# A change to a kernel

A Trainium2 kernel in raw Bass. Each change is traced through the code before it is run; then its result is given, and at the end why.

## The inputs

From the reference program:

~~~python
D_MODEL = 1024
BATCH = 1
SEQ = 512
DEPTH = 2
HEAD_DIM = 64
N_HEADS = D_MODEL // HEAD_DIM
BRANCH_WIDTH = N_HEADS * HEAD_DIM
N_MIXERS = 2
DILATED_PAIRS = ((128, 1), (512, 4), (2048, 16))
N_DIL_GROUPS = len(DILATED_PAIRS)
T5_BUCKETS = 32
T5_MAX_DISTANCE = 1024
GRID_W = 64
NA_ROWS = 8
NA_COLS = 16
NA_COL_BLOCK = 16
NA_SLAB = NA_COL_BLOCK + NA_COLS
RMS_EPS = 1e-6
NEG_INF = -1e30
N_A_LAYERS = (DEPTH + N_MIXERS - 1) // N_MIXERS
N_B_LAYERS = DEPTH // N_MIXERS
A_IN_COLS = N_DIL_GROUPS * 3 * BRANCH_WIDTH + BRANCH_WIDTH
B_IN_COLS = 4 * BRANCH_WIDTH
DEPTH_2 = 1
RWKV_HEADS = 8
RWKV_HEAD_DIM = 64
RWKV_WIDTH = RWKV_HEADS * RWKV_HEAD_DIM
DECAY_LORA = 64
ICLR_LORA = 64
GN_EPS = 64e-5
ATT_HEADS = 8
ATT_HEAD_DIM = 64
ATT_WIDTH = ATT_HEADS * ATT_HEAD_DIM
KV_LATENT = 128
IDX_HEADS = 8
IDX_HEAD_DIM = 64
TOPK_MAX = 256
Q_BLOCK = 128
NUM_BUCKETS = 32
MAX_DISTANCE = 128
NORM_EPS = 1e-6
N_SHIFT = 3 * RWKV_WIDTH + DECAY_LORA + ICLR_LORA
def setup_inputs(seed=0):
    out = dict(first_inputs(seed))
    for name, value in second_inputs(seed + 1).items():
        if name != "x":
            out[name + "_2"] = value
    return out
def setup_inputs(seed=0):
    import zlib
    import numpy as np
    out = dict(_drawn_inputs(seed))
    spreads = {}
    factors = {'norm_gain': 8.0,
     'a_q_gain': 8.0,
     'a_k_gain': 8.0,
     't5_bias': 8.0,
     'b_q_gain': 8.0,
     'b_k_gain': 8.0,
     'b_rpb': 7.016,
     'ada_b_2': 5.012,
     'norm_g_2': 4.584,
     'w2_2': 7.31,
     'a0_2': 2.811,
     'k_k_2': 49.984,
     'k_a_2': 4.95,
     'lnx_g_2': 64.0,
     'lnx_b_2': 200.0,
     'kv_norm_g_2': 24.944,
     'w_uk_2': 3.067,
     'rel_bias_2': 42.914,
     'w0_2': 3.783}
    for name, (base, spread) in spreads.items():
        noise = np.random.default_rng([zlib.crc32(name.encode()), seed]).standard_normal(out[name].shape)
        drawn = base * np.exp(spread * noise) if base else spread * noise
        out[name] = __import__('jax').numpy.asarray(drawn.astype(out[name].dtype))
    for name, factor in factors.items():
        out[name] = (out[name] * factor).astype(out[name].dtype)
    return out
~~~

## The kernel

This version passes the check below. Parts that the changes do not touch are left out, as marked.

~~~python
from contextlib import ExitStack
import numpy as np
import concourse.bass as bass
from concourse import mybir
F32 = mybir.dt.float32
F32R = mybir.dt.float32r
ALU = mybir.AluOpType
ACT = mybir.ActivationFunctionType
P = 128
SEQ = 512
D = 1024
KT = D // P
HEADS = 16
HD = 64
PAIRS = HEADS // 2
EPS = 1e-6
MODS = 3 * KT
ADA_SLOTS = 3
BH = 3
NEG = -1e30
HUGE = 3e38
LN_EXP_SET = "natural_log_exp_and_others"
T5_BUCKETS = 32
REL = 256
# ... lines 25 to 32 left out
CH = 64
NCH = SEQ // CH
LEVELS = 6
CONST_COLS = {}
def shape_constants():
# ... lines 38 to 43 left out
    segs = []
    for blk, k0, n in ((0, 0, 256), (1, 0, 384), (3, 256, 256)):
# ... lines 46 to 63 left out
    for group in (general, parts):
        at = 0
# ... lines 66 to 69 left out
    def buckets_a(rel):
        half, exact = T5_BUCKETS // 2, T5_BUCKETS // 4
# ... lines 72 to 106 left out
    T.held = []
    nc.all_engine_barrier()
def col(tile, k):
    return tile[:, k:k + 1]
def stage_in(nc, T, I):
    with ExitStack() as ctx:
        sb = lambda n, s: ctx.enter_context(nc.sbuf_tensor(n, s, F32))
        sem = lambda n: T.sem(n)
# ... lines 115 to 134 left out
        at = {8 * REL: REL}
        with nc.Block() as block:
# ... lines 137 to 186 left out
            def _(act):
# ... lines 188 to 192 left out
                for i in range(2):
                    half = slice(i * D // 2, (i + 1) * D // 2)
# ... lines 195 to 210 left out
                nc.scalar.activation(T.rn[:, :], ps_ss[:, :], ACT.Ln, scale=1.0 / D, bias=T.eps[:, 0:1]).then_inc(s_ln, 1)
                act.wait_ge(s_ln, 1)
                nc.scalar.activation(T.rn[:, :], T.rn[:, :], ACT.Exp, scale=-0.5).then_inc(s_ln, 1)
# ... lines 214 to 224 left out
def add_square(nc, dve, T, sq, squared, added, k):
# ... lines 226 to 228 left out
    nc.vector.tensor_tensor(T.rn[:, :], T.rn[:, :], sq[:, k % 2, :], ALU.add).then_inc(added, 1)
def split_product(nc, out, lh, ll, rh, rl, first, last):
    nc.tensor.matmul(out, lh, rl, start=first, stop=False)
    nc.tensor.matmul(out, ll, rh, start=False, stop=False)
    return nc.tensor.matmul(out, lh, rh, start=False, stop=last)
def attention_layer(nc, T, I, L):
    G = L.groups
    NQK = 2 * G
    GATE = NQK
    UNITS = NQK + 1 + (2 if L.turn_v else 4)
    NR = NQK + (2 if L.turn_v else 1)
    VB = 0 if L.turn_v else G
    RING = L.ring
# ... lines 242 to 248 stand in the diff
    w_out = I[L.w_out][0].rearrange("(k p) n -> p k n", p=P)
    X, Y, HH, HL = L.x, L.y, T.HH, T.HL
    N_RING = NR * PAIRS + KT
    order = [("ring", n) for n in range(RING)]
    feed = {}
    for p in range(PAIRS):
        for u in range(UNITS):
# ... lines 256 to 265 left out
    place = {b: n for n, b in enumerate(order)}
    def wait_slot_free(eng, b):
        if b[0] == "v":
            if b[1]:
                eng.wait_ge(s_proj, UNITS * b[1])
        elif b[1] >= RING:
            p, u = divmod(b[1] - RING, NR)
            if p < PAIRS:
                eng.wait_ge(s_proj, UNITS * p + u + 1)
            else:
                eng.wait_ge(s_op, b[1] - RING - NR * PAIRS + 1)
    def slot_of(b):
        return RING + b[2] if b[0] == "v" else b[1] % RING
    def block_src(b):
        if b[0] == "v":
            c0 = L.w_cols(NR + b[2], b[1])
            return w_in[:, :, c0:c0 + P]
        p, i = divmod(b[1], NR)
        if p < PAIRS:
            return w_in[:, :, L.w_cols(i, p):L.w_cols(i, p) + P]
        m = b[1] - NR * PAIRS
        return w_out[:, :, m * P:(m + 1) * P]
    with ExitStack() as ctx:
        sb = lambda n, s: ctx.enter_context(nc.sbuf_tensor(f"{name}_{n}", s, F32))
        pb = lambda n, s: ctx.enter_context(nc.psum_tensor(f"{name}_{n}", s, F32))
        rb = lambda n, s: ctx.enter_context(nc.sbuf_tensor(f"{name}_{n}", s, F32R))
        sem = lambda n: T.sem(f"{name}_{n}")
        raw = sb("w_raw", [P, RAW, KT, P])
        wh, wl = rb("w_high", [P, RING + VB, KT, P]), rb("w_low", [P, RING + VB, KT, P])
        qk = sb("qk", [P, 2, NQK, SEQ])
        vt = sb("v", [P, 2, 4, VW])
        gate = sb("gate", [P, 2, SEQ])
        sq = sb("sq", [P, 2, SEQ])
        sqh, sql = rb("sq_high", [P, SEQ]), rb("sq_low", [P, SEQ])
        gtmp = sq[:, 0, :]
        rn = sb("rn", [P, SEQ])
# ... lines 302 to 309 stand in the diff
        total = sb("total", [P, 2])
        inv = sb("inv", [P, 2])
        if L.turn_v:
            vfm = sb("v_feature_major", [P, SEQ])
        if L.masked:
            raw_bias = sb("raw_bias", [P, BH, L.raw_cols])
# ... lines 316 to 318 left out
            ada_w = sb("ada_w", [P, ADA_SLOTS, D])
            ada_sum = sb("ada_sum", [P, 3, D])
            s_as = sem("ada_summed")
            cvec, cact, adab = sb("cvec", [P, KT]), sb("cact", [P, KT]), sb("adab", [P, MODS])
            ps_mod = pb("mod", [P, 512])
# ... lines 324 to 332 stand in the diff
        s_wh, s_wl = sem("w_high"), sem("w_low")
        s_hh, s_yh = sem("h_high"), sem("y_high")
        s_yl = sem("y_low")
        s_bias = [sem(f"bias{i}") for i in range(BH)]
        s_bm = sem("bias_masked")
        s_nsq, s_nss, s_nln, s_nr, s_ht, s_h = sem("nsq"), sem("nss"), sem("nln"), sem("nr"), sem("ht"), sem("h")
        s_g, s_acc = sem("gains_ready"), sem("squares_added")
        s_proj, s_pf = sem("projected"), sem("proj_free")
# ... lines 341 to 351 stand in the diff
        @block.sync
        def _(sp):
            def load(n):
# ... lines 355 to 357 left out
            with nc.allow_non_contiguous_dma(reason="per-feature gains, once"):
                for half in range(2):
                    for n, (src, gi) in enumerate(L.gain_src):
                        sp.dma_start(gains[half * HD:(half + 1) * HD, n:n + 1], src(gi)).then_inc(s_small, 16)
            if L.masked:
                sp.dma_start(T.band[:, :], I["k_band"]).then_inc(s_band, 16)
                with nc.allow_non_contiguous_dma(reason="per-feature vectors, once"):
                    for dst, src, k in ((cvec, I["c_2"][0], KT), (adab, I["ada_b_2"][0], MODS)):
# ... lines 366 to 370 left out
        def _(pe):
            def sum_squares(p, u):
                n = NQK * p + u
# ... lines 374 to 378 left out
            def project(p, u):
                n = UNITS * p + u
                if n >= 2:
                    pe.wait_ge(s_pf, n - 1)
                out = ps_proj[:, n % 2, :]
                if u < NR:
                    b = ("ring", NR * p + u)
                    pe.wait_ge(s_wl, place[b] + 1)
                    i = slot_of(b)
                    for k in range(KT):
                        if n == 0:
                            pe.wait_ge(s_h, k + 1)
                        mm = split_product(nc, out, wh[:, i, k, :], wl[:, i, k, :], HH[:, k, :], HL[:, k, :], k == 0,
                                           k == KT - 1)
                        if k == 3 and 1 <= u <= NQK:
                            sum_squares(p, u - 1)
                elif L.turn_v:
                    pe.wait_ge(s_pf, UNITS * p + NQK + 2)
                    for c in range(4):
                        mm = nc.tensor.transpose(out[:, c * P:(c + 1) * P], vfm[:, c * P:(c + 1) * P], T.ident)
                else:
                    c = u - GATE - 1
                    if c == 0:
                        pe.wait_ge(s_wl, place["v", p, G - 1] + 1)
                    cs = slice(c * P, (c + 1) * P)
                    for k in range(KT):
                        mm = split_product(nc, out[:, 0:VW].rearrange("p (g n) -> p g n", g=G),
# ... lines 406 to 457 stand in the diff
                if k == 0:
                    pe.wait_ge(s_wl, place[b] + 1)
                    if m == 0:
                        pe.wait_ge(s_pf, UNITS * PAIRS)
# ... lines 462 to 469 left out
            def early_out(k):
                for m in range(EARLY):
                    out_product(m, k)
            def modulate(n):
                if n == 0:
                    pe.wait_ge(s_as, MODS)
                mm = nc.tensor.matmul(ps_mod[:, n:n + 1], ada_sum[:, n // KT, n % KT * P:(n % KT + 1) * P],
                                      T.ones[:, 0:1], start=True, stop=True)
                if n == MODS - 1:
# ... lines 479 to 502 stand in the diff
                if m >= EARLY:
                    for k in range(KT):
                        out_product(m, k)
            pe.wait_ge(s_ln, NQK * PAIRS)
# ... lines 507 to 509 left out
        def _(act):
            nc.scalar.preload_act_table_set(LN_EXP_SET)
            def load_bias(head):
                act.dma_start((raw_bias if L.masked else bias)[:, head % BH, :], L.bias_ap(head))\
                    .then_inc(s_bias[head % BH], 16)
# ... lines 515 to 520 left out
            for k in range(KT):
                act.wait_ge(s_ht, k + 1)
                nc.scalar.activation(HH[:, k, :], logits[:, k % 2, 0:SEQ], ACT.Copy).then_inc(s_hh, 1)
# ... lines 524 to 527 left out
            for head in range(BH):
                load_bias(head)
            def inv_norm(p, u):
                n = NQK * p + u
                act.wait_ge(s_ss, n + 1)
                if n:
                    act.wait_ge(s_pf, UNITS * p + u if u else UNITS * (p - 1) + NQK)
                nc.scalar.activation(rn[:, :], ps_ss[:, :], ACT.Ln, scale=1.0 / HD, bias=T.eps[:, 0:1]).then_inc(s_ln, 1)
                act.wait_ge(s_ln, n + 1)
                nc.scalar.activation(rn[:, :], rn[:, :], ACT.Exp, scale=-0.5).then_inc(s_r, 1)
            def after_projection(p, u):
                act.wait_ge(s_proj, UNITS * p + u + 1)
                if u < NQK:
                    n = NQK * p + u
                    if n >= 2:
                        act.wait_ge(s_sql, n - 1)
                    if p and u == 0:
                        act.wait_ge(s_pf, UNITS * (p - 1) + GATE + 1)
                    nc.scalar.activation(sq[:, u % 2, :], ps_proj[:, (UNITS * p + u) % 2, :], ACT.Square).then_inc(s_sq, 1)
                    act.wait_ge(s_sq, n + 1)
                    if n:
                        act.wait_ge(s_ss, n)
                    nc.scalar.activation(sqh[:, :], sq[:, u % 2, :], ACT.Copy).then_inc(s_sqh, 1)
                if u == GATE:
                    if p:
                        act.wait_ge(s_pf, UNITS * (p - 1) + GATE + 1)
                    act.wait_ge(s_sql, NQK * p + NQK - 1)
# ... lines 555 to 583 stand in the diff
            if L.masked:
                act.wait_ge(s_cin, 32)
                nc.scalar.activation(cact[:, :], cvec[:, :], ACT.Exp, scale=-1.0).then_inc(s_ce, 1)
            for u in range(UNITS):
                if 1 <= u <= NQK:
                    inv_norm(0, u - 1)
                after_projection(0, u)
# ... lines 591 to 611 stand in the diff
                    split_high(order[first_free + m])
                act.wait_ge(s_xn, m + 1)
                if m == 0:
                    act.wait_ge(s_pf, UNITS * PAIRS)
# ... lines 616 to 619 left out
            nc.scalar.activation(T.rn[:, :], ps_ss[:, :], ACT.Ln, scale=1.0 / D, bias=T.eps[:, 0:1]).then_inc(s_nln, 1)
            act.wait_ge(s_nln, 1)
            nc.scalar.activation(T.rn[:, :], T.rn[:, :], ACT.Exp, scale=-0.5).then_inc(s_nr, 1)
        @block.gpsimd
        def _(pool):
# ... lines 625 to 629 left out
            def mask(head):
                pool.wait_ge(s_bias[head % BH], 16 * (head // BH + 1))
                if head >= BH:
                    q, h = divmod(head - BH, 2)
                    pool.wait_ge(s_l2, SLOTS * q + SLOTS - 1 + h)
                for c0, w, r0, m0 in L.mask_plan:
                    nc.gpsimd.tensor_tensor(bias[:, head % BH, c0:c0 + w], raw_bias[:, head % BH, r0:r0 + w],
                                            T.band[:, m0:m0 + w], ALU.add).then_inc(s_bm, 1)
# ... lines 638 to 665 left out
        def _(dve):
            def h_low(k):
                dve.wait_ge(s_hh, k + 1)
                nc.vector.tensor_tensor(HL[:, k, :], logits[:, k % 2, 0:SEQ], HH[:, k, :], ALU.subtract).then_inc(s_h, 1)
# ... lines 670 to 677 left out
            dve.wait_ge(s_small, 16 * 2 * NQK)
            for n in range(0, NQK, 2):
                nc.vector.tensor_scalar(col(gains, n), col(gains, n), HD ** -0.5, None, ALU.mult).then_inc(s_g, 1)
            dve.wait_ge(s_g, G)
            def take(p, u):
                n = UNITS * p + u
                src = ps_proj[:, n % 2, :]
                d = p % 2
                if u < NQK:
                    dve.wait_ge(s_r, NQK * p + u + 1)
                    if u % 2 == 0:
                        out = qk[:, d, u, :].rearrange("p (r j) -> p r j", j=P)[:, :, ::-1]
                        v = lambda x: x.rearrange("p (r j) -> p r j", j=P)
                        nc.vector.scalar_tensor_tensor(out=out, in0=v(src), scalar=col(gains, u), in1=v(rn[:, :]),
                                                       op0=ALU.mult, op1=ALU.mult).then_inc(s_pf, 1)
                    else:
                        nc.vector.scalar_tensor_tensor(out=qk[:, d, u, :], in0=src, scalar=col(gains, u), in1=rn[:, :],
                                                       op0=ALU.mult, op1=ALU.mult).then_inc(s_pf, 1)
                elif u == GATE:
                    dve.wait_ge(s_ge, p + 1)
                    nc.vector.tensor_scalar(gtmp, gtmp, 1.0, None, ALU.add).then_inc(s_gs, 1)
                    dve.wait_ge(s_gs, 2 * p + 1)
                    nc.vector.reciprocal(gtmp, gtmp).then_inc(s_gs, 1)
                    dve.wait_ge(s_gs, 2 * p + 2)
                    nc.vector.tensor_tensor(gate[:, d, :], src, gtmp, ALU.mult).then_inc(s_pf, 1)
                elif L.turn_v:
                    dve.wait_ge(s_proj, n + 1)
                    out = vfm[:, :] if u == GATE + 1 else vt[:, d, :, :].rearrange("p c n -> p (c n)")
                    nc.vector.tensor_copy(out, src).then_inc(s_pf, 1)
# ... lines 707 to 714 stand in the diff
                else:
                    dve.wait_ge(s_bias[head % BH], 16 * (head // BH + 1))
                dve.wait_ge(s_S, A + 1)
# ... lines 718 to 759 stand in the diff
                nc.vector.tensor_scalar(cact[:, :], cact[:, :], 1.0, None, ALU.add).then_inc(s_c, 1)
                dve.wait_ge(s_c, 1)
                nc.vector.reciprocal(cact[:, :], cact[:, :]).then_inc(s_c, 1)
                dve.wait_ge(s_c, 2)
# ... lines 764 to 789 stand in the diff
                        dve.wait_ge(s_c, 3)
                        nc.vector.tensor_scalar(into, rows, col(cact, 0), None, ALU.mult).then_inc(s_as, 1)
                    else:
                        dve.wait_ge(s_as, n - 2)
                        nc.vector.scalar_tensor_tensor(out=into, in0=rows, scalar=col(cact, n // 3), in1=into,
                                                       op0=ALU.mult, op1=ALU.add).then_inc(s_as, 1)
            if L.masked:
                dve.wait_ge(s_mod, 1)
                nc.vector.tensor_tensor(T.mod[:, :], ps_mod[:, 0:MODS], adab[:, :], ALU.add)
            for m in range(KT):
                dve.wait_ge(s_op, m + 1)
                out, i0, i1 = L.reorder(L.x_out[:, m, :], ps_proj[:, m % 2, :], X[:, m, :])
                nc.vector.tensor_tensor(out, i0, i1, ALU.add).then_inc(s_xn, 1)
# ... lines 803 to 805 left out
def layer_a(T, I):
    L = Space()
    L.name, L.index, L.groups = "a", 0, 3
# ... lines 809 to 815 stand in the diff
    L.gain_src = [((lambda g: I["a_q_gain"][0, g].rearrange("(d o) -> d o", o=1)) if t == 0 else
                   (lambda g: I["a_k_gain"][0, g].rearrange("(d o) -> d o", o=1)), g)
                  for g in range(3) for t in range(2)]
# ... lines 819 to 826 stand in the diff
    def reorder(out, psum, x):
        o = out.rearrange("p (j c r) -> p c r j", j=16, c=4, r=8)
        v = lambda a: a.rearrange("p (c r j) -> p c r j", c=4, r=8, j=16)
        return o, v(psum), v(x)
    L.reorder = reorder
    return L
def layer_b(T, I):
    L = Space()
    L.name, L.index, L.groups = "b", 1, 1
# ... lines 836 to 853 stand in the diff
                                  ap=[[8, 16], [B_Y * 8, 8], [1, 384]])
    def reorder(out, psum, x):
# ... lines 856 to 858 left out
    L.reorder = reorder
    return L
class Ring:
    def __init__(self, nc, T, name, tile, blocks):
# ... lines 863 to 865 left out
        for n, pieces in enumerate(blocks):
# ... lines 867 to 873 left out
    def at(self, n):
# ... lines 875 to 877 left out
C_COLS = dict(pr=0, pk=512, pv=1024, wdad=1536, za=1664, q=2176, ckv=2688, zb=2816, qi=3328, ki=3840, wi=3904,
# ... lines 879 to 883 left out
def modulated_projections(nc, T, I):
    X, HH, HL = T.X0, T.HH, T.HL
    with ExitStack() as ctx:
        sb = lambda n, s: ctx.enter_context(nc.sbuf_tensor(f"m_{n}", s, F32))
        pb = lambda n, s: ctx.enter_context(nc.psum_tensor(f"m_{n}", s, F32))
        sem = lambda n: T.sem(f"m_{n}")
# ... lines 890 to 913 left out
        for kind in ("ckv", "ki", "qi"):
            n = 4 if kind == "qi" else 1
            for j in range(n):
                plan.append((kind, TILE0[kind] + j))
                c0 = C_COLS[kind] + j * P
# ... lines 919 to 1040 left out
def sparse_attention(nc, T, I):
# ... lines 1042 to 1045 left out
    with ExitStack() as ctx:
        sb = lambda n, s: ctx.enter_context(nc.sbuf_tensor(f"s_{n}", s, F32))
        pb = lambda n, s: ctx.enter_context(nc.psum_tensor(f"s_{n}", s, F32))
        sem = lambda n: T.sem(f"s_{n}")
        wuk, wuv = sb("wuk", [P, 512]), sb("wuv", [P, 512])
        rb = lambda n, s: ctx.enter_context(nc.sbuf_tensor(f"s_{n}", s, F32R))
        kt, vt = sb("kt", [P, 4, SEQ]), sb("vt", [P, 4, 512])
# ... lines 1053 to 1058 left out
        now, before = sb("now", [P, 2, SEQ]), T.Y[:, 2:4, :]
# ... lines 1060 to 1062 left out
        logits, probs, pt = sb("logits", [P, 2, SEQ]), sb("probs", [P, 2, SEQ]), sb("pt", [P, 4, P])
        relu = probs
        peak, total, inv = sb("peak", [P, 2]), sb("total", [P, 2]), sb("inv", [P, 2])
        ytok = T.rn[:, 0:2 * P].rearrange("p (n t) -> p n t", t=P)
        ps_p = pb("proj", [P, 2, 512])
        ps_s = pb("scores", [P, 2, 512])
        ps_a = ps_s
        ps_pt = pb("turned", [P, 512])
        ps_o, ps_y = pb("o", [P, 512]), pb("y", [P, 512])
# ... lines 1072 to 1076 left out
        s_S, s_l, s_exp, s_T, s_pt, s_O, s_rc, s_o, s_YT, s_y = (
            sem(n) for n in ("scores", "logits", "probs", "turned", "pt", "o", "inv", "o_kept", "y_turned", "y_kept"))
# ... lines 1079 to 1095 left out
        def _(sp):
            def load(u):
                c0 = plan[u][2]
# ... lines 1099 to 1112 left out
        def _(pe):
# ... lines 1114 to 1139 left out
            for n, (i, h) in enumerate(index):
                w = (i + 1) * P
                hp = slice(h % 2 * HD, (h % 2 + 1) * HD)
# ... lines 1143 to 1150 left out
            for g in range(NUN + 4):
                if g < NUN:
                    i, h = units[g]
                    hp = slice(h % 2 * HD, (h % 2 + 1) * HD)
# ... lines 1155 to 1187 left out
        def _(act):
# ... lines 1189 to 1198 left out
            def take(u):
                kind, tile, _ = plan[u]
                src = ps_p[:, u % 2, :]
                act.wait_ge(s_proj, u + 1)
                if kind == "q":
                    v = lambda a: a.rearrange("p (r j) -> p r j", j=P)
                    nc.scalar.activation(v(T.tile(tile))[:, :, ::-1], v(src), ACT.Copy, scale=HD ** -0.5).then_inc(s_pt_k, 1)
                else:
                    n = u - 4
                    if n == 0:
                        act.wait_ge(s_onemu, 1)
                        act.wait_ge(s_zero, 1)
                    if n >= 2:
                        act.wait_ge(s_mix, n - 1)
                    nc.scalar.activation(now[:, n % 2, :], src, ACT.Copy, scale=col(one_mu, tile))
                    nc.scalar.activation(before[:, n % 2, 1:SEQ], src[:, 0:SEQ - 1], ACT.Copy,
                                         scale=col(mu, tile)).then_inc(s_pt_k, 1)
                if u + SPLIT < NU:
                    split_high(u + SPLIT)
# ... lines 1218 to 1227 left out
            for g in range(NUN + 1):
                if g < NUN:
# ... lines 1230 to 1234 left out
                    nc.scalar.activation(probs[:, g % 2, 0:w], logits[:, g % 2, 0:w], ACT.Exp, scale=-1.0,
                                         bias=col(peak, g % 2), accum_out=col(total, g % 2)).then_inc(s_exp, 1)
# ... lines 1237 to 1280 left out
        def _(dve):
# ... lines 1282 to 1335 left out
            at = 0
# ... lines 1337 to 1356 left out
def recurrent(nc, T, I):
# ... lines 1358 to 1361 left out
    STEPS = [("mt", "v"), ("nt", "v"), ("pq", "v"), ("at", "s"), ("bt", "s"), ("kt", "s"), ("vt", "s"), ("m0", "v")]
# ... lines 1363 to 1369 left out
    BANKS = 4
    with ExitStack() as ctx:
        sb = lambda n, s: ctx.enter_context(nc.sbuf_tensor(f"r_{n}", s, F32))
        pb = lambda n, s: ctx.enter_context(nc.psum_tensor(f"r_{n}", s, F32))
        sem = lambda n: T.sem(f"r_{n}")
        bd = {n: sb("bd_" + n, [P, NCH, P]) for n in ("a", "b", "k", "bh", "kh", "v")}
        mt, nt, X, XT, Z, vt = (sb(n, [P, NCH, P]) for n in ("mt", "nt", "x", "xt", "z", "vt"))
        qt = sb("qt", [P, NCH, CH])
        xat, gg, bt, kc = (sb(n, [P, 2, NCH, P]) for n in ("xat", "gg", "bt", "kc"))
        ptm = sb("pt", [P, 2, NCH, CH])
# ... lines 1380 to 1389 left out
        T.before, T.upto, T.pairs = part("before"), part("upto"), part("pairs")
        T.levels = part("levels").rearrange("p (n t) -> p n t", t=P)
# ... lines 1392 to 1437 left out
        def _(pe):
# ... lines 1439 to 1458 left out
            def matrices(p, i, half):
                name = STEPS[i][0]
                n = step_no(p, name, half)
                bank = ps_m[n % BANKS]
# ... lines 1463 to 1580 left out
        def _(pool):
# ... lines 1582 to 1602 left out
            def prepare(p):
                g = nc.gpsimd
                carry = lambda c: hkeep(p - 2, c) if p >= 2 else None
                ch = lambda x: x[:, :].rearrange("p (c n) -> p c n", n=CH)
# ... lines 1607 to 1662 left out
        def _(act):
# ... lines 1664 to 1699 left out
            def take(p, i, half):
                name, e = STEPS[i]
                if e != "s":
                    return
                n = step_no(p, name, half)
                bank = ps_m[n % BANKS]
                d, cs = p % 2, slice(4 * half, 4 * half + 4)
                act.wait_ge(s_m, n + 1)
                dst = {"at": xat, "bt": bt, "kt": kc, "nv": gg, "kv": kc, "gg": gg, "xa": xat}.get(name)
                if name == "at" and half == 0 and p >= 2:
                    act.wait_ge(s_ym, NCH * (p - 1))
                if name == "vt":
                    out, src = vt[:, cs, :], bank[:, :, :]
                elif name == "qv":
                    out, src = T.Y[:, p, 4 * half * CH:4 * (half + 1) * CH].rearrange("p (c n) -> p c n", n=CH), bank[:, :, 0:CH]
                else:
                    out, src = dst[:, d, cs, :], bank[:, :, :]
                nc.scalar.activation(out, src, ACT.Copy).then_inc(s_take["s"], 1)
# ... lines 1718 to 1728 left out
            for p in range(NP):
                act.wait_ge(s_gn, NP + p + 1)
                nc.scalar.activation(t[p][:, :], ps_m[p].rearrange("p a b -> p (a b)"), ACT.Ln, scale=1.0 / HD,
                                     bias=geps[:, 0:1]).then_inc(s_gs, 1)
# ... lines 1733 to 1735 left out
        def _(dve):
# ... lines 1737 to 1760 left out
            def take(p, i, half):
# ... lines 1762 to 1765 left out
                bank = ps_m[n % BANKS]
# ... lines 1767 to 1841 left out
def merge(nc, T, I, out):
    X, HH, HL, Y = T.X0, T.HH, T.HL, T.Y
    BANKS = 6
    SPLIT = 3
    with ExitStack() as ctx:
        sb = lambda n, s: ctx.enter_context(nc.sbuf_tensor(f"f_{n}", s, F32))
        pb = lambda n, s: ctx.enter_context(nc.psum_tensor(f"f_{n}", s, F32))
        sem = lambda n: T.sem(f"f_{n}")
# ... lines 1850 to 1864 left out
        s_proj, s_exp, s_step, s_take = sem("projected"), sem("exp"), sem("step"), sem("taken")
        s_y, s_m = sem("gated"), sem("merged")
# ... lines 1867 to 1869 left out
        s_sq, s_ss, s_ln, s_r, s_o, s_turn, s_tok = (
# ... lines 1871 to 1880 left out
        for j in range(8):
            c0 = (C_COLS["za"] + j * P) if j < 4 else (C_COLS["zb"] + (j - 4) * P)
# ... lines 1883 to 1909 left out
        def _(pe):
# ... lines 1911 to 1925 left out
            for n in range(8):
                r, half = n // 2, n % 2
# ... lines 1928 to 2052 left out
def build(nc, I, out):
# ... lines 2054 to 2056 left out
    with ExitStack() as ctx:
        sb = lambda n, s: ctx.enter_context(nc.sbuf_tensor(n, s, F32))
        T = Space()
        T.held = []
        def sem(name):
            T.held.append(nc.alloc_semaphore(name=name))
            return T.held[-1]
        T.sem = sem
        T.stored = nc.alloc_semaphore(name="stored")
        T.consts = sb("consts", [P, CONST_COLS["all"][1]])
        part = lambda n: T.consts[:, CONST_COLS[n][0]:CONST_COLS[n][0] + CONST_COLS[n][1]]
        T.ident, T.ones, T.pair_ones = part("ident"), part("ones"), part("pair_ones")
        T.X0, T.Y = sb("X0", [P, KT, SEQ]), sb("Y", [P, KT, SEQ])
        T.HH, T.HL = (ctx.enter_context(nc.sbuf_tensor(n, [P, KT, SEQ], F32R)) for n in ("h_high", "h_low"))
        T.pair_ones_r = ctx.enter_context(nc.sbuf_tensor("pair_ones_r", [P, P], F32R))[:, :]
        T.eps = sb("eps", [P, 1])
        T.norm_gain = sb("norm_gain", [P, 3, KT])
        T.rn = sb("rn", [P, SEQ])
        T.mod, T.wi = sb("mod", [P, MODS]), sb("wi", [P, 32])
        T.causal = part("causal")
# ... lines 2077 to 2099 left out
    arrays, I = {}, {}
# ... lines 2101 to 2103 left out
        I[name] = nc.dram_tensor(f"in_{name}_dram", a.shape, _mybir.dt.from_np(a.dtype), kind="ExternalInput").ap()
# ... lines 2105 to 2108 left out
~~~

## The check

Each version is built for the chip and then run in the instruction-level simulator with its race detector on. The run must end, and the outputs must be finite and agree with the reference within bounds. A version can fail by a data race, a semaphore race, a deadlock, NaN or inf, wrong values, a read of memory that it has not written, or a refusal by the build. The simulator fills memory that was never written with NaN and refuses most reads of bytes that still belong to an earlier tile.

## Change 1, to the kernel above

~~~diff
--- before.py
+++ after.py
@@ -242,7 +242,8 @@
     RAW = L.raw
     SLOTS = 8
     EARLY = 2
-    N_ATT = PAIRS * SLOTS
+    ROWS = 4
+    STEPS = PAIRS * ROWS
     VW = G * P
     name = L.name
     w_in = I[L.w_in][0].rearrange("(k p) n -> p k n", p=P)
@@ -302,8 +303,7 @@
         bias = sb("bias", [P, BH, L.bias_cols])
         logits = sb("logits", [P, 2, max(L.max_cols, SEQ)])
         probs = sb("probs", [P, 2, L.max_cols])
-        pt = sb("pt", [P, L.max_cols // P, P])
-        ytok = sb("ytok", [P, 2, P])
+        pt = sb("pt", [P, 2, L.max_cols // P, P])
         gains = sb("gains", [P, NQK])
         ngain = T.norm_gain[:, L.index, :]
         peak = sb("peak", [P, 4])
@@ -324,9 +324,8 @@
             s_cin, s_ce, s_c, s_mod = sem("c_in"), sem("c_exp"), sem("c_step"), sem("mod")
             s_ada = [sem(f"ada{i}") for i in range(ADA_SLOTS)]
         ps_proj = pb("proj", [P, 2, 512])
-        ps_s = pb("scores", [P, L.score_cols])
+        ps_s = pb("scores", [P, L.score_banks, 512])
         ps_pt = pb("turned", [P, 2, 512])
-        ps_o = pb("o", [P, 512])
         ps_ss = pb("ss", [P, 512])
         s_small = sem("gains_in")
         s_w = [sem(f"w{i}") for i in range(RAW)]
@@ -341,11 +340,12 @@
         s_sq, s_ss, s_ln, s_r = sem("squared"), sem("sum_sq"), sem("ln"), sem("r")
         s_sqh, s_sql = sem("sq_high"), sem("sq_low")
         s_ge, s_gs = sem("gate_exp"), sem("gate_step")
+        s_Sh = sem("shared_bank_half")
         s_S, s_l1, s_l2 = sem("scores_ready"), sem("peak_a"), sem("logits_ready")
         s_exp = sem("probs_ready")
         s_Ta, s_Tb, s_pa, s_pbk = sem("turned_a"), sem("turned_b"), sem("pt_a"), sem("pt_b")
-        s_O, s_rc, s_o = sem("o_ready"), sem("inv_ready"), sem("o_kept")
-        s_YT, s_y = sem("y_turned"), sem("y_kept")
+        s_O, s_rc, s_pn = sem("o_ready"), sem("inv_ready"), sem("probs_normal")
+        s_y = sem("y_kept")
         s_op, s_xn = sem("out_proj"), sem("x_new")
         in_slot = [[u for u in range(UNITS) if L.at[u] == s] for s in range(SLOTS)]
         block = ctx.enter_context(nc.Block())
@@ -406,52 +406,52 @@
                                            HH[:, k, cs], HL[:, k, cs], wh[:, RING:, k, :], wl[:, RING:, k, :], k == 0,
                                            k == KT - 1)
                 mm.then_inc(s_proj, 1)
-            def scores(p, a):
-                A, r, h, d = SLOTS * p + a, a // 2, a % 2, p % 2
-                if a == 0:
+            def scores(t):
+                p, r = divmod(t, ROWS)
+                if r == 0:
                     pe.wait_ge(s_pf, UNITS * p + NQK)
-                if A:
-                    pe.wait_ge(s_l2, A)
-                hp = slice(h * HD, (h + 1) * HD)
-                for c0, kt, k0, w in L.score_plan[r]:
-                    mm = nc.tensor.matmul(ps_s[:, c0:c0 + w], qk[hp, d, 2 * kt, r * P:(r + 1) * P],
-                                          qk[hp, d, 2 * kt + 1, k0:k0 + w], start=True, stop=True)
-                mm.then_inc(s_S, 1)
-            def turn(p, a):
-                A, r = SLOTS * p + a, a // 2
-                pe.wait_ge(s_exp, A + 1)
+                if t:
+                    pe.wait_ge(s_l2, 2 * t)
+                shared = [n for n, piece in enumerate(L.score_plan[r]) if piece[1] == 2]
+                for n, (h, bank, c0, kt, k0, w, final) in enumerate(L.score_plan[r]):
+                    hp = slice(h * HD, (h + 1) * HD)
+                    if shared and n == shared[2]:
+                        pe.wait_ge(s_Sh, t + 1)
+                    mm = nc.tensor.matmul(ps_s[:, bank, c0:c0 + w], qk[hp, p % 2, 2 * kt, r * P:(r + 1) * P],
+                                          qk[hp, p % 2, 2 * kt + 1, k0:k0 + w], start=True, stop=True)
+                    if final:
+                        mm.then_inc(s_S, 1)
+                    if shared and n == shared[1]:
+                        mm.then_inc(s_Sh, 1)
+            def turn(t, h):
+                A, r = 2 * t + h, t % ROWS
+                pe.wait_ge(s_pn, A + 1)
                 n = len(L.chunks[r])
-                if A:
-                    pe.wait_ge(s_pa, A)
-                    pe.wait_ge(s_pbk, A)
-                split = (n + 1) // 2
-                for c in range(split):
-                    mm = nc.tensor.transpose(ps_pt[:, 0, c * P:(c + 1) * P], probs[:, A % 2, c * P:(c + 1) * P], T.ident)
-                mm.then_inc(s_Ta, 1)
-                for c in range(split, n):
-                    mm = nc.tensor.transpose(ps_pt[:, 1, (c - split) * P:(c - split + 1) * P],
-                                             probs[:, A % 2, c * P:(c + 1) * P], T.ident)
+                if A >= L.turn_lag:
+                    pe.wait_ge(s_pa, A - L.turn_lag + 1)
+                    pe.wait_ge(s_pbk, A - L.turn_lag + 1)
+                for c in range(n):
+                    bank, c0 = L.turn_at(h, c)
+                    mm = nc.tensor.transpose(ps_pt[:, bank, c0:c0 + P], probs[:, h, c * P:(c + 1) * P], T.ident)
+                    if c == L.act_chunks(n) - 1:
+                        mm.then_inc(s_Ta, 1)
                 mm.then_inc(s_Tb, 1)
-            def apply_v(p, a):
-                A, r, h, d = SLOTS * p + a, a // 2, a % 2, p % 2
-                if a == 0:
+            def apply_v(t):
+                p, r = divmod(t, ROWS)
+                if r == 0:
                     pe.wait_ge(s_pf, UNITS * (p + 1))
-                pe.wait_ge(s_pa, A + 1)
-                pe.wait_ge(s_pbk, A + 1)
-                if A:
-                    pe.wait_ge(s_o, A)
-                if A >= 3:
-                    pe.wait_ge(s_y, (A - 1) // 2)
+                pe.wait_ge(s_pa, 2 * t + 2)
+                pe.wait_ge(s_pbk, 2 * t + 2)
+                if t >= 2:
+                    pe.wait_ge(s_y, t - 1)
+                bank, c0 = L.o_at(t)
                 ch = L.chunks[r]
                 for c, (vtile, vg) in enumerate(ch):
-                    mm = nc.tensor.matmul(ps_o[:, 0:HD], pt[:, c, :],
-                                          vt[:, d, vtile, vg * P + h * HD:vg * P + (h + 1) * HD],
-                                          start=(c == 0), stop=(c == len(ch) - 1))
+                    for h in range(2):
+                        mm = nc.tensor.matmul(ps_pt[h * HD:(h + 1) * HD, bank, c0:c0 + P],
+                                              vt[:, p % 2, vtile, vg * P + h * HD:vg * P + (h + 1) * HD], pt[:, h, c, :],
+                                              start=(c == 0), stop=(c == len(ch) - 1))
                 mm.then_inc(s_O, 1)
-            def turn_y(p, r):
-                n = 4 * p + r
-                pe.wait_ge(s_o, min(2 * n + 3, N_ATT))
-                nc.tensor.transpose(ps_o[:, P:2 * P], ytok[:, r % 2, :], T.ident).then_inc(s_YT, 1)
             def out_product(m, k):
                 b = ("ring", NR * PAIRS + m)
                 i = slot_of(b)
@@ -479,24 +479,25 @@
                     mm.then_inc(s_mod, 1)
             for u in range(UNITS):
                 project(0, u)
-            for g in range(N_ATT + 4):
-                if g < N_ATT:
-                    scores(g // SLOTS, g % SLOTS)
-                if 1 <= g <= N_ATT:
-                    turn((g - 1) // SLOTS, (g - 1) % SLOTS)
-                if 2 <= g <= N_ATT + 1:
-                    apply_v((g - 2) // SLOTS, (g - 2) % SLOTS)
-                if g < N_ATT - SLOTS:
-                    for u in in_slot[g % SLOTS]:
-                        project(g // SLOTS + 1, u)
-                elif g < N_ATT:
-                    if L.masked:
-                        for n in range(3 * (g % SLOTS), 3 * (g % SLOTS) + 3):
-                            modulate(n)
-                    if g % SLOTS >= 2:
-                        early_out(g % SLOTS - 2)
-                if g >= 4 and g % 2 == 0 and (g - 4) // 2 < 4 * PAIRS:
-                    turn_y((g - 4) // 8, (g - 4) // 2 % 4)
+            for t in range(STEPS + 1):
+                p, r = divmod(t, ROWS)
+                if t < STEPS:
+                    scores(t)
+                for half in range(2):
+                    slot = 2 * r + half
+                    if t:
+                        turn(t - 1, half)
+                    if p < PAIRS - 1:
+                        for u in in_slot[slot]:
+                            project(p + 1, u)
+                    elif t < STEPS:
+                        if L.masked:
+                            for n in range(3 * slot, 3 * slot + 3):
+                                modulate(n)
+                        if slot >= 2:
+                            early_out(slot - 2)
+                if t:
+                    apply_v(t - 1)
             for k in range(KT - 2, KT):
                 early_out(k)
             for m in range(KT):
@@ -555,29 +556,29 @@
                     nc.scalar.activation(gtmp, ps_proj[:, (UNITS * p + u) % 2, :], ACT.Exp, scale=-1.0).then_inc(s_ge, 1)
                 for b in feed[p, u]:
                     split_high(b)
-            def exps(p, a):
-                A = SLOTS * p + a
-                n = sum(w for _, _, _, w in L.score_plan[a // 2])
+            def exps(t, h):
+                A, p, r = 2 * t + h, t // ROWS, t % ROWS
+                n = P * len(L.chunks[r])
                 act.wait_ge(s_l2, A + 1)
                 if A >= 2:
                     act.wait_ge(s_Tb, A - 1)
-                    act.wait_ge(s_rc, A - 1)
-                nc.scalar.activation(probs[:, A % 2, 0:n], logits[:, A % 2, 0:n], ACT.Exp, scale=-1.0,
-                                     bias=col(peak, 2 * (A % 2) + 1), accum_out=col(total, A % 2)).then_inc(s_exp, 1)
-                if a >= SLOTS - 2 and 2 * p + a % 2 + BH < HEADS:
-                    load_bias(2 * p + a % 2 + BH)
+                nc.scalar.activation(probs[:, h, 0:n], logits[:, h, 0:n], ACT.Exp, scale=-1.0,
+                                     bias=col(peak, 2 * h + 1), accum_out=col(total, h)).then_inc(s_exp, 1)
+                if r == ROWS - 1 and 2 * p + h + BH < HEADS:
+                    load_bias(2 * p + h + BH)
             def y_high(k):
                 act.wait_ge(s_y, 4 * (k + 1))
                 if k == 0:
                     act.wait_ge(s_proj, UNITS * PAIRS)
                 nc.scalar.activation(HH[:, k, :], Y[:, k, :], ACT.Copy).then_inc(s_yh, 1)
-            def keep_pt(p, a):
-                A = SLOTS * p + a
-                split = (len(L.chunks[a // 2]) + 1) // 2
+            def keep_pt(t, h):
+                A = 2 * t + h
+                n = L.act_chunks(len(L.chunks[t % ROWS]))
+                bank, c0 = L.turn_at(h, 0)
                 act.wait_ge(s_Ta, A + 1)
-                if A:
-                    act.wait_ge(s_O, A)
-                nc.scalar.activation(pt[:, 0:split, :], ps_pt[:, 0, 0:split * P].rearrange("p (c n) -> p c n", n=P),
+                if t:
+                    act.wait_ge(s_O, t)
+                nc.scalar.activation(pt[:, h, 0:n, :], ps_pt[:, bank, c0:c0 + n * P].rearrange("p (c n) -> p c n", n=P),
                                      ACT.Copy).then_inc(s_pa, 1)
             def load_ada(n):
                 act.dma_start(ada_w[:, n % ADA_SLOTS, :], ada[:, n // 3, n % 3, :]).then_inc(s_ada[n % ADA_SLOTS], 16)
@@ -591,21 +592,24 @@
             if L.masked:
                 for n in range(ADA_SLOTS):
                     load_ada(n)
-            for g in range(N_ATT + 4):
-                if g < N_ATT:
-                    exps(g // SLOTS, g % SLOTS)
-                if 1 <= g <= N_ATT:
-                    keep_pt((g - 1) // SLOTS, (g - 1) % SLOTS)
-                if g < N_ATT - SLOTS:
-                    for u in in_slot[g % SLOTS]:
-                        if 1 <= u <= NQK:
-                            inv_norm(g // SLOTS + 1, u - 1)
-                        after_projection(g // SLOTS + 1, u)
-                if N_ATT - SLOTS <= g < N_ATT - 1:
-                    y_high(g - N_ATT + SLOTS)
-                if L.masked and g % 2 == 0 and g and ADA_SLOTS + g // 2 - 1 < MODS:
-                    act.wait_ge(s_as, g // 2)
-                    load_ada(ADA_SLOTS + g // 2 - 1)
+            for t in range(STEPS + 1):
+                p, r = divmod(t, ROWS)
+                for half in range(2):
+                    slot = 2 * r + half
+                    if t:
+                        keep_pt(t - 1, half)
+                    if t < STEPS:
+                        exps(t, half)
+                    if p < PAIRS - 1:
+                        for u in in_slot[slot]:
+                            if 1 <= u <= NQK:
+                                inv_norm(p + 1, u - 1)
+                            after_projection(p + 1, u)
+                    elif t < STEPS and slot < KT - 1:
+                        y_high(slot)
+                if L.masked and t and ADA_SLOTS + t - 1 < MODS:
+                    act.wait_ge(s_as, t)
+                    load_ada(ADA_SLOTS + t - 1)
             y_high(KT - 1)
             for m in range(KT):
                 if first_free + m < len(order):
@@ -707,8 +711,8 @@
                 else:
                     dve.wait_ge(s_proj, n + 1)
                     nc.vector.tensor_copy(vt[:, d, u - GATE - 1, :], src[:, 0:VW]).then_inc(s_pf, 1)
-            def soft_peak(p, a):
-                A, r, h, d = SLOTS * p + a, a // 2, a % 2, p % 2
+            def soft_peak(t, h):
+                A, p, r = 2 * t + h, t // ROWS, t % ROWS
                 head = 2 * p + h
                 if L.masked:
                     dve.wait_ge(s_bm, 3 * (head + 1))
@@ -718,42 +722,37 @@
                 if A >= 2:
                     dve.wait_ge(s_exp, A - 1)
                 segs = L.bias_plan[r]
-                last = col(peak, 2 * (A % 2) + 1)
-                for n, (c0, w, b0) in enumerate(segs):
+                first, last = col(peak, 2 * h), col(peak, 2 * h + 1)
+                for n, (banks, c0, w, l0, b0) in enumerate(segs):
                     final = n == len(segs) - 1
                     if n:
                         dve.wait_ge(s_l1, A + 1)
                     nc.vector.tensor_tensor_reduce(
-                        logits[:, A % 2, c0:c0 + w], ps_s[:, c0:c0 + w], bias[:, head % BH, b0:b0 + w], -1.0,
-                        HUGE if n == 0 else col(peak, 2 * (A % 2)), ALU.add, ALU.min,
-                        last if final else col(peak, 2 * (A % 2))).then_inc(s_l2 if final else s_l1, 1)
-            def invert(p, a):
-                A = SLOTS * p + a
+                        logits[:, h, l0:l0 + w], ps_s[:, banks[h], c0[h]:c0[h] + w], bias[:, head % BH, b0:b0 + w], -1.0,
+                        HUGE if n == 0 else first, ALU.add, ALU.min,
+                        last if final else first).then_inc(s_l2 if final else s_l1, 1)
+            def normal(t, h):
+                A = 2 * t + h
+                n = P * len(L.chunks[t % ROWS])
                 dve.wait_ge(s_exp, A + 1)
-                if A >= 2:
-                    dve.wait_ge(s_o, A - 1)
-                nc.vector.reciprocal(col(inv, A % 2), col(total, A % 2)).then_inc(s_rc, 1)
-            def keep_pt(p, a):
-                A = SLOTS * p + a
-                n = len(L.chunks[a // 2])
-                split = (n + 1) // 2
+                nc.vector.reciprocal(col(inv, h), col(total, h)).then_inc(s_rc, 1)
+                dve.wait_ge(s_rc, A + 1)
+                nc.vector.tensor_scalar(probs[:, h, 0:n], probs[:, h, 0:n], col(inv, h), None, ALU.mult).then_inc(s_pn, 1)
+            def keep_pt(t, h):
+                A = 2 * t + h
+                n = len(L.chunks[t % ROWS])
+                n0 = L.act_chunks(n)
+                bank, c0 = L.turn_at(h, n0)
                 dve.wait_ge(s_Tb, A + 1)
-                if A:
-                    dve.wait_ge(s_O, A)
-                nc.vector.tensor_copy(pt[:, split:n, :], ps_pt[:, 1, 0:(n - split) * P].rearrange("p (c n) -> p c n", n=P))\
-                    .then_inc(s_pbk, 1)
-            def keep_o(p, a):
-                A, r, h = SLOTS * p + a, a // 2, a % 2
-                dve.wait_ge(s_O, A + 1)
-                dve.wait_ge(s_rc, A + 1)
-                if A >= 4:
-                    dve.wait_ge(s_YT, (A - 2) // 2)
-                nc.vector.tensor_scalar(ytok[:, r % 2, h * HD:(h + 1) * HD], ps_o[:, 0:HD], col(inv, A % 2), None,
-                                        ALU.mult).then_inc(s_o, 1)
-            def keep_y(p, r):
-                n = 4 * p + r
-                dve.wait_ge(s_YT, n + 1)
-                nc.vector.tensor_tensor(Y[:, p, r * P:(r + 1) * P][:, ::-1], ps_o[:, P:2 * P],
+                if t:
+                    dve.wait_ge(s_O, t)
+                nc.vector.tensor_copy(pt[:, h, n0:n, :],
+                                      ps_pt[:, bank, c0:c0 + (n - n0) * P].rearrange("p (c n) -> p c n", n=P)).then_inc(s_pbk, 1)
+            def keep_y(t):
+                p, r = divmod(t, ROWS)
+                bank, c0 = L.o_at(t)
+                dve.wait_ge(s_O, t + 1)
+                nc.vector.tensor_tensor(Y[:, p, r * P:(r + 1) * P][:, ::-1], ps_pt[:, bank, c0:c0 + P],
                                         gate[:, p % 2, r * P:(r + 1) * P][:, ::-1], ALU.mult).then_inc(s_y, 1)
             if L.masked:
                 dve.wait_ge(s_ce, 1)
@@ -764,26 +763,28 @@
                 nc.vector.tensor_tensor(cact[:, :], cact[:, :], cvec[:, :], ALU.mult).then_inc(s_c, 1)
             for u in range(UNITS):
                 take(0, u)
-            for g in range(N_ATT + 4):
-                if g < N_ATT:
-                    soft_peak(g // SLOTS, g % SLOTS)
-                if 1 <= g <= N_ATT:
-                    invert((g - 1) // SLOTS, (g - 1) % SLOTS)
-                    keep_pt((g - 1) // SLOTS, (g - 1) % SLOTS)
-                if 2 <= g <= N_ATT + 1:
-                    keep_o((g - 2) // SLOTS, (g - 2) % SLOTS)
-                if g < N_ATT - SLOTS:
-                    for u in in_slot[g % SLOTS]:
-                        if u and not (L.turn_v and u == UNITS - 1):
-                            take(g // SLOTS + 1, u - 1)
-                        if L.turn_v and u == UNITS - 2:
-                            take(g // SLOTS + 1, u)
-                    if g % SLOTS == SLOTS - 1:
-                        take(g // SLOTS + 1, UNITS - 1)
-                if g >= 4 and g % 2 == 0 and (g - 4) // 2 < 4 * PAIRS:
-                    keep_y((g - 4) // 8, (g - 4) // 2 % 4)
-                if L.masked and g % 2 == 1 and g // 2 < MODS:
-                    n = g // 2
+            for t in range(STEPS + 1):
+                p, r = divmod(t, ROWS)
+                if t < STEPS:
+                    soft_peak(t, 0)
+                    soft_peak(t, 1)
+                for half in range(2):
+                    if t:
+                        keep_pt(t - 1, half)
+                    if p < PAIRS - 1:
+                        for u in in_slot[2 * r + half]:
+                            if u and not (L.turn_v and u == UNITS - 1):
+                                take(p + 1, u - 1)
+                            if L.turn_v and u == UNITS - 2:
+                                take(p + 1, u)
+                    if t < STEPS:
+                        normal(t, half)
+                if p < PAIRS - 1 and r == ROWS - 1:
+                    take(p + 1, UNITS - 1)
+                if t:
+                    keep_y(t - 1)
+                if L.masked and t < MODS:
+                    n = t
                     dve.wait_ge(s_ada[n % ADA_SLOTS], 16 * (n // ADA_SLOTS + 1))
                     rows, into = ada_w[:, n % ADA_SLOTS, :], ada_sum[:, n % 3, :]
                     if n < 3:
@@ -809,7 +810,7 @@
     L.w_in, L.w_out = "a_w_in", "a_w_out"
     L.x, L.y, L.x_out = T.X0, T.Y, T.Y
     L.ring, L.raw, L.v_after, L.turn_v = 3, 2, [1, 3, 5], False
-    L.score_cols = 1024
+    L.score_banks, L.turn_lag = 3, 1
     width = HEADS * HD
     L.w_cols = lambda i, p: ((i // 2 * 3 + i % 2) * width if i < 6 else 9 * width if i == 6
                              else ((i - 7) * 3 + 2) * width) + p * P
@@ -819,8 +820,13 @@
     L.at = [0, 0, 1, 2, 3, 3, 4, 5, 6, 6, 7]
     L.masked = False
     L.bias_cols, L.max_cols = A_BIAS, 768
-    L.score_plan = [[(0, 0, 0, 512), (512, 1, r * P, P), (640, 2, r * P, P)] for r in range(4)]
-    L.bias_plan = [[(0, 512, (3 - r) * P), (512, 256, 7 * P)] for r in range(4)]
+    L.score_plan = [[(0, 0, 0, 0, 0, 256, False), (1, 2, 256, 1, r * P, P, False), (1, 2, 384, 2, r * P, P, False),
+                     (0, 0, 256, 0, 256, 256, False), (1, 1, 0, 0, 0, 256, False), (0, 2, 0, 1, r * P, P, False),
+                     (0, 2, P, 2, r * P, P, True), (1, 1, 256, 0, 256, 256, True)] for r in range(4)]
+    L.bias_plan = [[((0, 1), (0, 0), 512, 0, (3 - r) * P), ((2, 2), (0, 256), 256, 512, 7 * P)] for r in range(4)]
+    L.act_chunks = lambda n: 4
+    L.turn_at = lambda h, c: (c // 4, c % 4 * P)
+    L.o_at = lambda t: (1, 256 + t % 2 * P)
     L.chunks = [[(c, 0) for c in range(4)] + [(r, 1), (r, 2)] for r in range(4)]
     L.bias_ap = lambda h: bass.AP(tensor=I["scr_a"].tensor, offset=h * A_ROWS * REL,
                                   ap=[[1, P], [REL, A_ROWS], [1, P]])
@@ -836,18 +842,22 @@
     L.w_in, L.w_out = "b_w_in", "b_w_out"
     L.x, L.y, L.x_out = T.Y, T.X0, T.X0
     L.ring, L.raw, L.v_after, L.turn_v = 3, 3, [], True
-    L.score_cols = 512
+    L.score_banks, L.turn_lag = 2, 2
     width = HEADS * HD
     L.w_cols = lambda i, p: (0, 1, 3, 2)[i] * width + p * P
     L.gain_src = [(lambda g: I["b_q_gain"][0].rearrange("(d o) -> d o", o=1), 0),
                   (lambda g: I["b_k_gain"][0].rearrange("(d o) -> d o", o=1), 0)]
-    L.at = [0, 1, 2, 4, 6]
+    L.at = [0, 2, 4, 6, 7]
     L.masked = True
     L.bias_cols, L.raw_cols, L.max_cols = B_MASK, 384, 384
     spans = [(0, 256), (0, 384), (P, 384), (256, 256)]
     seg0 = [0, 256, 256, 640]
-    L.score_plan = [[(0, 0, k0, w)] for k0, w in spans]
-    L.bias_plan = [[(0, w, s0)] for (k0, w), s0 in zip(spans, seg0)]
+    L.score_plan = [[(h, h, n * P, 0, k0 + n * P, P, n == w // P - 1) for n in range(w // P) for h in range(2)]
+                    for k0, w in spans]
+    L.bias_plan = [[((0, 1), (0, 0), w, 0, s0)] for (k0, w), s0 in zip(spans, seg0)]
+    L.act_chunks = lambda n: (n + 1) // 2
+    L.turn_at = lambda h, c: (h, c * P)
+    L.o_at = lambda t: (t % 2, 384)
     L.chunks = [[(k0 // P + c, 0) for c in range(w // P)] for k0, w in spans]
     L.mask_plan = [(0, 256, P, 0), (256, 384, 0, 256), (640, 256, 0, 640)]
     L.bias_ap = lambda h: bass.AP(tensor=I["scr_b"].tensor, offset=h * 8 * B_Y * 8,
~~~

### Trace

1. The hunks in order.
- Constants: `N_ATT` becomes `ROWS = 4`, `STEPS = 32`.
- `pt` gains a head axis; `ytok` and `ps_o` go; `ps_s` becomes `[P, score_banks, 512]`.
- Semaphores: `s_Sh`, `s_pn` added; `s_o`, `s_YT` removed.
- PE: `scores(t)` covers both heads, `turn(t, h)` waits `s_pn`, `apply_v(t)` writes into `ps_pt`; new loop.
- ACT: `exps` drops the `s_rc` wait; `keep_pt` uses `turn_at`; new loop.
- DVE: `soft_peak` by bank, `normal` scales `probs`, `keep_pt`, `keep_y` read `ps_pt`; new loop.
- Layers a, b: new plans, `turn_at`, `o_at`, `turn_lag`; layer b `L.at`.

2. PSUM space. Layer a: proj 2, scores 3, turned 2, ss 1 = 8 banks. Layer b: mod 1, proj 2, scores 2, turned 2, ss 1 = 8. SBUF in layer a: `pt` grows from 3072 to 6144 bytes and `ytok` frees 1024, net +2048 per partition; the total cannot be formed from the printed lines.

3. Row tiles in `scores`, layer a. Head 0 reads partitions 0-63, head 1 reads 64-127, so they are different row tiles. The Trainium skill, "PSUM — Partial Sum Buffer", states that different row tiles may not write one bank at the same time. Bank 2 pieces are `shared = [1, 2, 5, 6]`: head 1 at n=1,2, head 0 at n=5,6. Piece 2 raises `s_Sh`, and `pe.wait_ge(s_Sh, t + 1)` stands before piece 5. Banks 0 and 1 have one head each. Step t+1 follows `s_l2 >= 2t+2`, which is behind all of step t. Closed.

4. Counts of `s_S`. Piece 6 makes 2t+1, piece 7 makes 2t+2, matching `dve.wait_ge(s_S, A + 1)`. Head 0 needs pieces 0,3,5,6; matmuls complete in program order. DVE reads banks 0 and 2 while piece 7 writes bank 1, a different bank. Layer b: both finals lie at the last n, h=0 then h=1, banks 0 and 1. `bias_plan` columns (bank 2, 0 for h=0, 256 for h=1, into logits 512) match the pieces.

5. `exps` without `s_rc`. Is `total[h]` rewritten before the reciprocal of A-2 read it? `s_Tb >= A-1` means turn A-2 ended, which waited `s_pn >= A-1`, raised after `dve.wait_ge(s_rc, A + 1)` of that unit. That chain also covers `probs[:, h]`. `inv[h]` is rewritten after `s_exp >= A+1`, behind the same chain. Safe.

6. `ps_pt` geometry, layer a. n=6 chunks; `turn_at` puts c=0..3 in bank 0, c=4,5 in bank 1 columns 0..256. ACT reads bank 0 after `s_Ta`, while PE writes bank 1; DVE reads bank 1 after `s_Tb`. `turn_lag = 1`: turn A waits `s_pa`, `s_pbk >= A`, so both copies of A-1 are done. `o_at(t)` is bank 1, columns 256 or 384.

7. Layer a, `keep_y(s)` against PE writes of bank 1. `keep_y(s)` reads bank 1 after `s_O >= s+1`. The next PE writer of bank 1 is `turn(s+1, 0)`, A=2s+2, issued in PE iteration s+2. Its waits: `s_pn >= 2s+3`, raised by `normal(s+1, 0)`, and `s_pa`, `s_pbk >= 2s+2`, raised by `keep_pt(s, 1)`. DVE iteration s+1 runs `keep_pt(s,0)`, `normal(s+1,0)`, `keep_pt(s,1)`, `normal(s+1,1)`, then `keep_y(s)`. Both waits are met before `keep_y(s)` issues. Is anything else in front? PE iteration s+2 opens with `scores(s+2)`, waiting `s_l2 >= 2s+4`, raised by `soft_peak(s+1, 1)` at the head of DVE iteration s+1, also before `keep_y(s)`. For s=0: PE issues `apply_v(0)`, `scores(2)` (`s_l2 >= 4`), `turn(1,0)` (`s_pn >= 3`, `s_pbk >= 2`); `keep_y(0)` waits `s_O >= 1` only. No `s_y` wait is in `turn`; `apply_v` alone has `pe.wait_ge(s_y, t - 1)`. So transposes c=4,5 of `turn(1,0)` write bank 1 columns 0..256 on all 128 partitions, unordered against `keep_y(0)` reading bank 1 columns 256..384. The columns are disjoint; the same skill page states that a different address in the same bank and quadrant still collides. No projection stands between `scores(2)` and `turn(1,0)` to add a wait. This is an unordered PSUM bank conflict.

8. Its timing. `keep_y(s)` can start as soon as `apply_v(s)` ends, taking one 128-column op, while PE runs eight score matmuls with the `s_Sh` stall and four bank 0 transposes before bank 1. In time the read usually ends first, unless DVE is held at `normal(s+1,1)` waiting for `s_exp`, or at the `take` for r=3. The ordering is missing on every step regardless. At s=30, `turn(31,0)` in iteration 32 has no `scores` in front, narrowing the gap.

9. Layer b, `ps_pt`. For n=3, `act_chunks` is 2: `turn_at(h, c)` puts all chunks in bank h. `s_Ta` fires after c=1, and ACT `keep_pt` reads bank h columns 0..256 while PE writes c=2 at 256..384 of the same bank. After `s_Tb`, DVE reads the same bank, with no order against the ACT read; reads against reads collide too by that page. For n=2, ACT reads c=0 while PE writes c=1. These overlap directly in time from t=0. Further, `o_at` is bank t%2 column 384: `keep_y(0)` reads bank 0 while `turn(1,0)` writes bank 0, waiting only `s_pa`, `s_pbk >= 1` and `s_pn >= 3`. A second and third bank conflict.

10. `apply_v` operands. Output `ps_pt[h*64:(h+1)*64, bank, c0:c0+P]`, stationary `vt` slice 128x64, moving `pt[:, h, c, :]`. The two heads are column tiles in different quadrants, so both `start=True` groups are independent. It waits `s_pa`, `s_pbk >= 2t+2`, so no copy reads its bank. In layer a `apply_v(t)` writes bank 1 while `keep_y(t-1)` may read it: the wait is `s_y >= t-1` only, but `s_pbk >= 2t+2` comes from DVE iteration t+1, behind `keep_y(t-1)` on the queue.

11. Deadlock. `apply_v` at r=0 waits `s_pf >= UNITS*(p+1)`; the last `take` is in DVE iteration r=3 of the previous pair. Layer b with `L.at = [0, 2, 4, 6, 7]`: slot 6 takes u=2 and u=3, project u=4 in slot 7 waits `s_pf >= 5p+4`, met. `y_high(6)` at t=31 waits `s_y >= 28`, from DVE iteration 28. `load_ada` waits `s_as >= t`, raised in DVE iteration t-1. `modulate(0)` waits 24, reached at t=23. `y_high(7)` waits 32 after the loop. No cycle appears; the `feed` and `out_product` lines are left out.

12. Values. `probs` is normalised before the transpose, the product comes out feature-major with reversed query columns, and `keep_y` reverses `Y` and `gate` as before. Consistent.

13. Weighing. Counts, values and space hold as far as printed. The faults are bank-level: first in layer a, `turn(1,0)` writing bank 1 unordered against `keep_y(0)`; then in layer b, ACT, DVE and PE on one bank of `ps_pt` on every unit, which overlaps on practically any schedule. The forecast is a data race of the PSUM bank conflict kind.

Verdict before the run: it fails with a data race (chance of passing: 7 in 100).

### Result

The version failed with a data race.

~~~text
PsumBankConflict: PSUM bank conflict (core 0): PE WRITE(a_turned) and the earlier DVE READ(a_turned) both use PSUM bank 6, partitions 0-31, and nothing orders them: the earlier instruction is DVE instruction #80 and engine PE is only synchronized with DVE instructions through #76.
Prior Instruction I-6228 : DVE TensorTensor wait:S[a_o_ready]>=1 out=[dt.float32@Y_set+127:[[4096, 128], [-1, 128]]] in=[dt.float32@a_turned_set+768:[[1024, 128], [1, 128]], dt.float32@a_gate_set+127:[[1024, 128], [-1, 128]]] op=AluOpType.mult  update:S[a_y_kept]++1
Current Instruction I-994 :  PE Matmult out=[dt.float32@a_turned_set+512:[[1024, 128], [1, 128]]] in=[dt.float32@consts_set:[[512, 128], [1, 128]], dt.float32@a_probs_set+512:[[1536, 128], [1, 128]]] start_tensor_calc=True stop_tensor_calc=True is_transpose=True tile_size=(128, 128) tile_position=(0, 0) 
~~~

## Trying a fix

Step 7 found it: DVE #80, I-6228, is `keep_y(0)` at `a_turned_set+768`; PE I-994, the `turn(1, 0)` transpose at +512, sees DVE only through #76. PE needs `s_y` before bank 1; layer b, step 9, needs one bank per reader.

~~~diff
--- before.py
+++ after.py
@@ -432,4 +432,6 @@
                     pe.wait_ge(s_pbk, A - L.turn_lag + 1)
                 for c in range(n):
+                    if t and h == 0 and c == L.act_chunks(n):
+                        pe.wait_ge(s_y, t)
                     bank, c0 = L.turn_at(h, c)
                     mm = nc.tensor.transpose(ps_pt[:, bank, c0:c0 + P], probs[:, h, c * P:(c + 1) * P], T.ident)
@@ -843,5 +845,5 @@
     L.x, L.y, L.x_out = T.Y, T.X0, T.X0
     L.ring, L.raw, L.v_after, L.turn_v = 3, 3, [], True
-    L.score_banks, L.turn_lag = 2, 2
+    L.score_banks, L.turn_lag = 2, 1
     width = HEADS * HD
     L.w_cols = lambda i, p: (0, 1, 3, 2)[i] * width + p * P
@@ -856,7 +858,7 @@
                     for k0, w in spans]
     L.bias_plan = [[((0, 1), (0, 0), w, 0, s0)] for (k0, w), s0 in zip(spans, seg0)]
-    L.act_chunks = lambda n: (n + 1) // 2
-    L.turn_at = lambda h, c: (h, c * P)
-    L.o_at = lambda t: (t % 2, 384)
+    L.act_chunks = lambda n: 1
+    L.turn_at = lambda h, c: (min(c, 1), max(c - 1, 0) * P)
+    L.o_at = lambda t: (1, 256 + t % 2 * P)
     L.chunks = [[(k0 // P + c, 0) for c in range(w // P)] for k0, w in spans]
     L.mask_plan = [(0, 256, P, 0), (256, 384, 0, 256), (640, 256, 0, 640)]
~~~

The wait puts `keep_y(t-1)` before the first bank 1 transpose of `turn(t, 0)`; that read ends DVE iteration t, which needs only PE iterations up to t, so no cycle forms. Layer b now gives ACT bank 0 and DVE bank 1, and lag 1 drains both before the next head. Counts and PSUM space stay. Chunks 1 and 2 end at column 256, below `o_at`. The remaining risk is a fault in left-out lines that the first stop hid. Chance of passing: 83 in 100.

The patched version passed the check.

The pass confirms that the patched lines are ordered in both layers, though the version was not run on a chip; no run tested the layer b hunks alone. The patch cures the fault. Layer b gives up its lag of 2 and its bank per head. The forecast's "that read ends DVE iteration t" fails in layer b for t below 24, where the `ada_sum` operation follows; the ordering argument stands. The plan's "needs one bank per reader" is stricter than the rule: waits that order PE, ACT and DVE on a shared bank would also do.

## Why change 1 failed

The rule, from the Trainium skill, "PSUM — Partial Sum Buffer", is that two engines must be ordered per bank and quadrant, even at disjoint columns. Before the change the output lay in `ps_o`, which `turn` never wrote, and `apply_v` waited on `s_o` and `s_y`, `turn_y` on `s_o`.

A chip would be harmed when the accesses overlap: that page reports status 1004 and wrong reads.

The trace in hindsight. Step 7 decided it, with correct counts.

The missing order that steps 9 and 13 name in layer b is real by the code. Only their timing is unsupported: "These overlap directly in time from t=0" and "overlaps on practically any schedule". In ACT's loop `keep_pt(t-1, 1)` follows `exps(t, 0)`, which waits `s_Tb >= 2t-1`. That count covers `turn(t-1, 0)`, not the last chunk of `turn(t-1, 1)`, which makes 2t. For head 0, `exps(t-1, 1)` waits at most `s_Tb >= 2t-2`, one short of `turn(t-1, 0)`. So the PE write and the ACT read are unordered, and overlap is possible, not certain. The ACT and DVE reads of one bank stay unordered. Step 8's "the read usually ends first" is unsupported too: no printed timing shows it. The failing run stopped in layer a, and the patched version mended both layers at once, so no run showed layer b's conflicts.

Step 11 could not read the left-out lines of `feed` and `out_product`; the patched version ran to its end with them, so they hold no deadlock there. Step 2's SBUF doubt is settled: the version built.

To carry over. When a change packs a second result into free columns of a PSUM bank already in use, list every read and write of that bank by PE, ACT and DVE, and find the waits that order each pair of accesses from different engines, and each pair of PE writes from different row tiles of one tiling mode, that share a quadrant. Disjoint columns in the same bank and quadrant give no protection.
